# A change to a kernel

A Trainium2 kernel in raw Bass. Each change is traced through the code before it is run; then its result is given, and at the end why.

## The inputs

From the reference program:

~~~python
D_MODEL = 1024
BATCH = 1
SEQ = 512
DEPTH = 2
D_MIX = D_MODEL
CHUNK = 128
A_GROUPS = 4
A_WIDTH = D_MIX // 4
A_HEAD = A_WIDTH // A_GROUPS
B_GROUPS = 4
B_WIDTH = D_MIX // 4
CONV_W = 3
C_HEADS = 4
C_WIDTH = D_MIX // 2
C_HEAD = C_WIDTH // C_HEADS
ROPE_BASE = 10000.0
D_PROJ = 2 * A_WIDTH + 3 * B_WIDTH + 4 * C_WIDTH
D_FF = 2816
MACARON = 0.5
EPS = 1e-6
N_EVEN = (DEPTH + 1) // 2
N_ODD = DEPTH // 2
POOL_DIM = D_MODEL // 2
POOL_WINDOWS = (2, 4, 8, 16)
N_POOL_GROUPS = len(POOL_WINDOWS)
POOL_GROUP_DIM = POOL_DIM // N_POOL_GROUPS
MLA_HEADS = 8
QK_NOPE_DIM = 64
QK_ROPE_DIM = 32
QK_DIM = QK_NOPE_DIM + QK_ROPE_DIM
V_HEAD_DIM = 64
Q_LORA_RANK = 256
KV_LORA_RANK = 128
Q_BLOCK = 128
EVEN_IN_DIM = POOL_DIM + Q_LORA_RANK + KV_LORA_RANK + QK_ROPE_DIM
EVEN_MIX_DIM = POOL_DIM + MLA_HEADS * V_HEAD_DIM
LRU_WIDTH = D_MODEL
LRU_HEADS = 4
LRU_HEAD_DIM = LRU_WIDTH // LRU_HEADS
CONV_WIDTH = 4
LRU_C = 8.0
MEM_TOKENS = 256
MEM_HEADS = 4
RMS_EPS = 1e-6
def setup_inputs(seed=0):
    out = dict(first_inputs(seed))
    for name, value in second_inputs(seed + 1).items():
        if name != "x":
            out[name + "_2"] = value
    return out
def setup_inputs(seed=0):
    import zlib
    import numpy as np
    out = dict(_drawn_inputs(seed))
    spreads = {}
    factors = {'ev_norm_2': 4.138,
     'ev_pool_scale_2': 4.693,
     'ev_q_norm_2': 8.0,
     'ev_kv_norm_2': 8.0,
     'od_norm_2': 4.72,
     'od_b_rgate_2': 8.0,
     'od_b_igate_2': 8.0,
     'xa_norm_x_2': 8.0,
     'xa_norm_mem_2': 8.0,
     'ffn_norm_2': 3.138,
     'final_norm_2': 2.792}
    for name, (base, spread) in spreads.items():
        noise = np.random.default_rng([zlib.crc32(name.encode()), seed]).standard_normal(out[name].shape)
        drawn = base * np.exp(spread * noise) if base else spread * noise
        out[name] = __import__('jax').numpy.asarray(drawn.astype(out[name].dtype))
    for name, factor in factors.items():
        out[name] = (out[name] * factor).astype(out[name].dtype)
    return out
~~~

## The kernel

This version passes the check below. Parts that the changes do not touch are left out, as marked.

~~~python
from contextlib import ExitStack
import numpy as np
import concourse.bass as bass
from concourse import mybir
F32 = mybir.dt.float32
F32R = mybir.dt.float32r
I32 = mybir.dt.int32
ALU = mybir.AluOpType
ACT = mybir.ActivationFunctionType
AX = mybir.AxisListType
P = 128
SEQ = 512
D = 1024
KD = D // P
NB = SEQ // P
# ... lines 16 to 19 left out
UNIT = KD * P
SLOTS = 4
AHEAD = 2
MEM = 256
# ... lines 24 to 28 left out
NOPE = 64
ROPE = 32
QK = NOPE + ROPE
XH = 4
LRU_HEADS = 4
LRU_C = 8.0
X_UNITS = (("xq", 0), ("xq", 1), ("xk", 0), ("xv", 0), ("xk", 1), ("xv", 1), ("xq", 2), ("xq", 3), ("xk", 2), ("xv", 2),
           ("xk", 3), ("xv", 3))
X_EARLY = 3
M3_UNITS = [("m3x", t) for t in range(5)] + [("m3w", 0), ("m3x", 5), ("m3x", 6), ("m3w", 1), ("m3x", 7), ("m3w", 2),
                                              ("m3g", 0), ("m3g", 1), ("m3w", 3)] + [("m3g", t) for t in range(2, 8)]
F_STAGE = (0, 2, 3, 5, 8, 11)
# ... lines 41 to 46 left out
def column_plan():
    layer = {}
    at = 0
# ... lines 50 to 55 left out
    at = 0
    for name, n in (("first", 8), ("final1", 8), ("qn", 2), ("kvn", 1), ("pool", 4), ("od", 8),
                    ("cw", 32), ("cb", 8), ("br", 8), ("bi", 8), ("lam", 8), ("xax", 16), ("xam", 16),
                    ("ffn", 16), ("final2", 8), ("freq", 1), ("sign", 1)):
# ... lines 60 to 64 left out
def unit_order():
    out = []
    def ffn(f):
        for m in range(KF):
            out.extend([("gate", f, m), ("up", f, m)])
# ... lines 70 to 73 left out
    def memory(a):
        for kind, h in X_UNITS:
            out.extend((kind, a, h, j) for j in range(2))
        out.extend(("xo", a, m) for m in range(KD))
# ... lines 78 to 84 left out
    memory(0)
    ffn(4)
    out.extend(M3_UNITS)
    out.extend(("o3", m) for m in range(KD))
    memory(1)
    ffn(5)
# ... lines 91 to 97 stand in the diff
SHARED = {
    "m1_vector": "ga ws rot_table centred centring z0 vinv vn hinv ret_n ret_g y1h y1 rot_c rot_s rot_in rope vT gg sm "
                 "sg ret qx state gbias gm cg cg2 z cv cvR cy",
    "m1_scalar": "gelu csq vroot hroot vtok ktok silu1 rsq vtg",
    "m1_tensor": "mean var hvar vturn kturn kv1 score1 inner gturn gmix",
    "m2_vector": "acc2 angle rope_table Rn c rk rk_s rk_c rk_turned cadd kv_rstd cn q_rstd latent pads pooled ub win "
# ... lines 104 to 115 left out
    "start_vector": "zero blocks gains",
}
SEMAPHORE = {event: name for name, events in SHARED.items() for event in events.split()}
class Signals:
# ... lines 120 to 126 left out
    def tick(self, name, *event, by=1):
        of = SEMAPHORE.get(name, name)
        self.counts[of] = self.counts.get(of, 0) + by
        self.values[(name, *event)] = self.counts[of]
        return self.handle(of), by
    def at(self, name, *event):
        return self.handle(SEMAPHORE.get(name, name)), self.known[(name, *event)] if self.known else 1
class Memory:
    def __init__(self, nc, ctx):
# ... lines 136 to 140 left out
        self.raw = [sb(f"raw{r}", UNIT) for r in range(SLOTS)]
        self.whi = [sb(f"whi{r}", UNIT, F32R) for r in range(SLOTS)]
        self.wlo = [sb(f"wlo{r}", UNIT, F32R) for r in range(SLOTS)]
        self.R, self.acc = sb("R", SEQ), sb("acc", SEQ)
        self.sq = sb("sq", SEQ)
        parts = self.scoped("sum", [("lo", SEQ, F32R), ("hi", SEQ, F32R)])
        self.acc_lo, self.acc_hi = parts["lo"], parts["hi"]
        self.xs, self.sd = sb("xs", SEQ), sb("sd", SEQ)
        self.rounded_ones = sb("rounded_ones", P, F32R, side="right")
        self.ones, self.ident = sb("ones", P, side="right"), sb("ident", P, side="right")
# ... lines 151 to 154 left out
        self.bank = [ctx.enter_context(nc.psum_tensor(f"bank{n}", [P, 512], F32)) for n in range(8)]
# ... lines 156 to 228 left out
    def rc(self, name, j=0, n=1):
        return self.rcol[:, RCOL[name] + j:RCOL[name] + j + n]
    def lc(self, l, name, j=0, n=1):
        return self.lcols[l][:, LCOL[name] + j:LCOL[name] + j + n]
def seq(t, k, n=SEQ):
    return t[:, k * n:(k + 1) * n]
# ... lines 235 to 244 left out
    name, at = {6: ("xax", 0), 7: ("ffn", 0), 8: ("od", 0), 9: ("xax", 8), 10: ("ffn", 8), 11: ("final2", 0)}[i]
# ... lines 246 to 256 left out
def score_part(bank, i, a=0, b=None):
    at = SCORE_AT[i][1]
    return bank[SCORE_AT[i][0]][:, at + a:at + (WIDE[i] if b is None else b)]
def tensor_program(pe, S, M):
    bank = M.bank
    holds = {}
    ring = [0]
    def claim(b, *emptied, also=None):
        for event in holds.get(b, ()):
            pe.wait_ge(*S.at(*event))
        holds[b] = (emptied, also) if also else (emptied,)
        return bank[b]
# ... lines 269 to 271 left out
    def part(key, out, pairs, which, first, last, arrive=None):
# ... lines 273 to 281 left out
        for k in which:
            mm = pe.matmul(out, seq(lo, k, P), pairs[k][0], start=False, stop=last and k == which[-1])
        if last:
            mm.then_inc(*S.tick("used", u))
    def unit(key, out, pairs, first=True, last=True, arrive=None):
# ... lines 287 to 295 left out
        for k, (h, l) in enumerate(pairs):
            mm = pe.matmul(out, seq(lo, k, P), h, start=False, stop=last and k == len(pairs) - 1)
        mm.then_inc(*S.tick("used", u))
    gx = [(seq(M.gxh, k), seq(M.gxl, k)) for k in range(KD)]
    def high(key, out, arrive=None):
        hi = M.whi[U[key] % SLOTS]
        pe.wait_ge(*S.at("hi", U[key]))
# ... lines 303 to 307 left out
    def low(key, out):
        lo = M.wlo[U[key] % SLOTS]
        pe.wait_ge(*S.at(*low_part(U[key])))
        for k in range(KD):
            mm = pe.matmul(out, seq(lo, k, P), gx[k][0], start=False, stop=k == KD - 1)
        mm.then_inc(*S.tick("used", U[key]))
    def project(key, out, i=None):
        unit(key, out, gx, arrive=[("gx", i - 1, k) for k in range(KD)] if i is not None else None)
# ... lines 316 to 320 left out
    def open_unit(key):
        u = U[key]
# ... lines 323 to 325 left out
    def total(emptied, of, n=SEQ):
        b = claim(7, *emptied)
        return pe.matmul(b[:, 0:n], M.ones[:, :], of, start=True, stop=True)
    def norm(i):
        if i in IN_PARTS:
            b = claim(7, "root", i)
# ... lines 332 to 336 left out
        pe.wait_ge(*S.at("acc", i - 1, KD - 1))
        total(("root", i), M.acc[:, :]).then_inc(*S.tick("sum", i))
# ... lines 339 to 345 left out
    def output(kind, a, i, pairs, arrive):
        banks = []
        for m in range(X_EARLY):
            banks.append(next_bank("xs", i, m))
            part((kind, a, m), banks[m][:, :], pairs, range(0, 6), True, False, arrive if m == 0 else None)
        for m in range(X_EARLY):
# ... lines 352 to 365 stand in the diff
    def ffn(f):
        i, T = F_STAGE[f], M.f[f]
        for m in range(KF):
            project(("gate", f, m), next_bank("a", f, m)[:, :], i if m == 0 else None)
            b = next_bank("u", f, m)
            high(("up", f, m), b[:, :])
            if m == 0 and f:
                norm(i)
            low(("up", f, m), b[:, :])
# ... lines 375 to 378 left out
    def mixer1(l):
        i, T = M1_STAGE[l], M.m1[l]
        def gate_means():
            pe.wait_ge(*S.at("blocks"))
            for n in range(2):
                b = claim(4 + n, "csq", l, n)
                pe.wait_ge(*S.at("gelu", l, n))
                pe.matmul(b[:, :], M.blocks[:, :], seq(T["vg"], n), start=True, stop=True).then_inc(*S.tick("mean", l, n))
        def gate_variances():
            for n in range(2):
                b = claim(4 + n, "vroot", l, n)
# ... lines 390 to 400 left out
        def head_variance(h):
            b = claim(6 if h == C_HEADS - 1 else 4, "hroot", l, h)
            pe.wait_ge(*S.at("rsq", l, h))
            pe.matmul(b[:, :], M.ones[:, :], T["rsq"][:, :], start=True, stop=True).then_inc(*S.tick("hvar", l, h))
        for h in range(C_HEADS):
# ... lines 406 to 414 left out
            b4 = claim(4, "vtok", l, h)
            pe.wait_ge(*S.at("vT", l, h))
            pe.wait_ge(*S.at("centring", l))
            for n in range(NB):
                mm = pe.matmul(seq(b4, n, P), seq(T["vT"], n, P), T["centring"][:, :], start=True, stop=True)
            mm.then_inc(*S.tick("vturn", l, h))
            b = next_bank("gg", l, h)
            high(("m1", l, 7 + 4 * h), b[:, :])
            b6 = claim(6, "ktok", l, h)
# ... lines 424 to 431 left out
            for n in range(NB - 1):
                mm = pe.matmul(seq(b7, n, P), seq(T["ktok"], n, P), seq(T["vtok"], n, P), start=True, stop=True)
            mm.then_inc(*S.tick("kv1", l, h))
            b5 = claim(5, "sm", l, h)
            pe.wait_ge(*S.at("rope", l, h, 1))
            for n in range(NB):
                mm = pe.matmul(seq(b5, n, P), seq(T["kr"], n, P), seq(T["qr"], n, P), start=True, stop=True)
            mm.then_inc(*S.tick("score1", l, h))
# ... lines 440 to 445 left out
            for n in range(NB):
                mm = pe.matmul(seq(b4, n, P), seq(T["vtok"], n, P), seq(T["sm"], n, P), start=False, stop=n == NB - 1)
            mm.then_inc(*S.tick("inner", l, h))
# ... lines 449 to 457 left out
        for j in range(2):
            b = claim(4 + j, "gbias", l, j)
            pe.wait_ge(*S.at("vtg", l, j))
            for k in range(2):
                for n in range(NB):
                    c = j * SEQ + n * P + k * 64
                    mm = pe.matmul(b[k * 64:k * 64 + 64, n * P:(n + 1) * P], T["vtg"][:, c:c + 64],
                                   seq(T["ws"], 2 * j + k, P), start=True, stop=True)
            mm.then_inc(*S.tick("gmix", l, j))
# ... lines 467 to 472 left out
    def mixer2():
# ... lines 474 to 476 left out
        pe.wait_ge(*S.at("acc", M2_STAGE - 1, KD - 1))
# ... lines 478 to 480 left out
        pe.matmul(sums[:, :], M.epsilons[:, :], M.acc[:, :], start=False, stop=True).then_inc(*S.tick("fsum"))
# ... lines 482 to 497 left out
        for n in range(NB):
# ... lines 499 to 503 left out
            mm = pe.matmul(b[:, :], T["cl2"][:, ts], M.whi[u % SLOTS][:, wide], start=False, stop=True)
            mm.then_inc(*S.tick("kv_up", NB + n) if n < NB - 1 else S.tick("used", u))
        for j in (0, 1):
            pe.wait_ge(*S.at("latent", j))
        for half in range(2):
            u = open_unit(("qup", half))
            for e in range(4):
                b = next_bank(*(("rot_a", half), ("rot_b", half), ("qnope", half, 1), ("qnope", half, 3))[e])
                for k in range(2):
                    mm = product3(b[:, :], u, slice((2 * e + k) * P, (2 * e + k + 1) * P), T[f"ch{k}"],
                                  T[f"cl{k}"], k == 0, k == 1)
                mm.then_inc(*S.tick("q_up", half, e) if e < 3 else S.tick("used", u))
# ... lines 516 to 537 left out
        def values(h):
            turn(h, (2,))
            b = claim(6, "yf", h)
            for j in (0, 1, 3, 2):
                pe.wait_ge(*S.at("pt2", h, 1 if j == 3 else j))
                mm = pe.matmul(b[0:64, j * P:SEQ], T["V"][:, j * SEQ + h * NOPE:j * SEQ + (h + 1) * NOPE],
                               T["pt"][:, COL_AT[j]:COL_AT[j] + SEQ - j * P], start=j == 0, stop=j == 2)
            mm.then_inc(*S.tick("pv2", h))
        def pool(j):
# ... lines 547 to 549 left out
            mm = product3(b[:, :], u, slice(j * P, (j + 1) * P), seq(T["yh"], j), seq(T["yl"], j), True, True)
            mm.then_inc(*S.tick("pool_up", j) if j < 3 else S.tick("used", u))
# ... lines 552 to 603 left out
    def memory(a):
        i, T = XA_STAGE[a], M.xa[a]
        mp = [(seq(T["mh"], k, MEM), seq(T["ml"], k, MEM)) for k in range(KD)]
        def token_norm():
            b = claim(7, "root", i)
            pe.wait_ge(*S.at("acc", i - 1, KD - 1))
            for n in range(NB):
                mm = pe.matmul(b[:, n:n + 1], seq(M.acc, n, P), M.ones[:, 0:1], start=True, stop=True)
            mm.then_inc(*S.tick("sum", i))
        def query(h, j):
            project(("xq", a, h, j), next_bank("Ql", a, h, j)[:, :], i if h == 0 and j == 0 else None)
        def key(h, j):
            unit(("xk", a, h, j), next_bank("Kl", a, h, j)[:, 0:MEM], mp)
        def value(h, j, banks):
# ... lines 618 to 626 left out
            for t in range(2):
                for k in range(4):
                    at = (4 * j + k) * MEM + t * P
                    mm = pe.matmul(banks[t][:, 0:MEM], T["mh"][:, at:at + P], seq(lo, k, MEM), start=False,
                                   stop=j == 1 and k == 3)
            mm.then_inc(*S.tick("used", u))
        def value_banks(h):
            return [next_bank("Vl", a, h, t) for t in range(2)]
        def scores(h):
# ... lines 636 to 639 left out
            for n in range(NB):
                b = claim(4 + n // 2, "exp3", a, h, n + 1) if n % 2 == 0 else b
                out = seq(b, n % 2, MEM)
                for j in range(2):
# ... lines 644 to 646 left out
                    mm = pe.matmul(out, T[f"Ql{x}"][:, ts], seq(T[f"Kh{x}"], j, MEM), start=False, stop=j == 1)
                if n % 2:
                    mm.then_inc(*S.tick("score3", a, h, n // 2))
# ... lines 650 to 658 left out
        def attend(h):
            x = h % 2
            for j in range(2):
# ... lines 662 to 665 left out
                for s in range(2):
# ... lines 667 to 669 left out
                    mm = pe.matmul(b[:, :], T[f"Vl{x}"][:, cols], seq(T["pth"], s), start=False, stop=s == 1)
                mm.then_inc(*S.tick("pv3", a, h, j))
        b = claim(6, "mroot", a)
        pe.wait_ge(*S.at("macc", a, 2))
        pe.matmul(b[:, 0:MEM], M.ones[:, :], T["msq"][:, 0:MEM], start=True, stop=True).then_inc(*S.tick("msum", a))
# ... lines 675 to 715 left out
        part(("xo", a, 0), banks[0][:, :], pairs, range(4, 6), False, False, arrive)
        banks.append(next_bank("xs", i, 1))
        part(("xo", a, 1), banks[1][:, :], pairs, range(0, 6), True, False)
        attend(XH - 1)
        banks.append(next_bank("xs", i, 2))
        part(("xo", a, 2), banks[2][:, :], pairs, range(0, 6), True, False)
        for m in range(X_EARLY):
            part(("xo", a, m), banks[m][:, :], pairs, range(6, KD), False, True, arrive if m == 0 else None)
        for m in range(X_EARLY, KD):
            unit(("xo", a, m), next_bank("xs", i, m)[:, :], pairs)
    def mixer3():
        T = M.m3
        def gate_products(h):
# ... lines 729 to 731 left out
            for o in range(4):
                b = claim(4 + o, "sig", h, o)
                for k in range(2):
                    mm = product3(b[:, :], u, slice((2 * o + k) * P, (2 * o + k + 1) * P), seq(T[f"xh{n}"], k),
                                  seq(T[f"xl{n}"], k), k == 0, k == 1)
                if o == 1:
                    mm.then_inc(*S.tick("half_gates", h))
            mm.then_inc(*S.tick("used", u))
# ... lines 740 to 766 left out
        for m in range(2):
            part(("o3", m), banks[m][:, :], pairs, range(4, 6), False, False, arrive if m == 0 else None)
        banks.append(next_bank("xs", M3_STAGE, 2))
        part(("o3", 2), banks[2][:, :], pairs, range(0, 6), True, False)
        for m in range(X_EARLY):
            part(("o3", m), banks[m][:, :], pairs, range(6, KD), False, True, arrive if m == 0 else None)
# ... lines 773 to 778 stand in the diff
        ffn(2 * l)
        mixer1(l)
        ffn(2 * l + 1)
    mixer2()
    memory(0)
    ffn(4)
# ... lines 785 to 788 left out
def scalar_program(act, S, M, T_in):
    bank = M.bank
    def split_hi(u):
        if u >= NU:
# ... lines 793 to 797 left out
        act.activation(M.whi[r][:, :], M.raw[r][:, :], ACT.Copy).then_inc(*S.tick("hi", u))
    def ahead(key):
        split_hi(U[key] + AHEAD)
    def root(i):
        act.wait_ge(*S.at("sum", i))
        act.wait_ge(*(S.at("rstd", i - 1) if i else S.at("acc", -1, KD - 1)))
        act.activation(M.sd[:, :], bank[7][:, :], ACT.Sqrt, bias=EPS, scale=1.0 / D).then_inc(*S.tick("root", i))
    def residual(i, keys):
        per, gain = len(keys) // KD, gain_after(M, i)
        if i == M3_STAGE - 1:
            act.wait_ge(*S.at("hidden", 4, KF - 1))
            act.dma_start(M.m3["pos"][:, :], T_in["pos"]).then_inc(*S.tick("pos3", by=16))
        if i == M2_STAGE - 1:
            act.wait_ge(*S.at("hidden", 3, KF - 1))
            act.dma_start(M.m2["rsin"][:, :].bitcast(I32), T_in["pos"]).then_inc(*S.tick("pos2", by=16))
        for m in range(KD):
# ... lines 814 to 816 left out
            if i == M3_STAGE - 1 and m == 2:
                act.wait_ge(*S.at("lam", "ready"))
                act.activation(M.m3["lt"][:, 0:8], M.m3["lt"][:, 0:8], ACT.Exp, scale=-1.0).then_inc(*S.tick("lam_exp"))
            if i == M2_STAGE - 1 and m == 2:
                for name in ("rsin", "rcos"):
                    act.wait_ge(*S.at("angle", name))
                    act.activation(M.m2[name][:, :], M.m2[name][:, :], ACT.Sin).then_inc(*S.tick("sin", name))
            if i + 1 in XA_STAGE and m == 3:
# ... lines 825 to 830 stand in the diff
            if i < F_STAGE[5]:
                act.activation(seq(M.gxh, m), seq(M.x, m), ACT.Copy, scale=gain(m)).then_inc(*S.tick("gxh", i, m))
            if i == M2_STAGE - 1:
# ... lines 834 to 850 stand in the diff
        for m in range(KF):
            ahead(("gate", f, m))
            if m == 0 and not f:
                root(i)
            ahead(("up", f, m))
            if m == 0 and f:
# ... lines 857 to 862 left out
    def mixer1(l):
        i, T = M1_STAGE[l], M.m1[l]
        act.wait_ge(*S.at("gx", i - 1, KD - 1))
        for t, src in ((T["ct"], T_in["cos"]), (T["sn"], T_in["sin"]), (T["dk"], T_in["decay"]),
                       (T["ws"], T_in["ws"][l]), (T["bs"], T_in["bs"][l])):
            act.dma_start(t[:, :], src).then_inc(*S.tick("tables", l, by=16))
# ... lines 869 to 882 left out
        for n in range(2):
            act.wait_ge(*S.at("var", l, n))
            act.activation(seq(T["vtg"], n), bank[4 + n][:, :], ACT.Sqrt, bias=EPS, scale=1.0 / 64).then_inc(
                *S.tick("vroot", l, n))
        def head_root(h):
# ... lines 888 to 890 left out
            act.activation(T["inv"][:, :], bank[6 if h == C_HEADS - 1 else 4][:, :], ACT.Sqrt, bias=EPS,
                           scale=1.0 / P).then_inc(*S.tick("hroot", l, h))
        for h in range(C_HEADS):
# ... lines 894 to 901 left out
            act.activation(T["vtok"][:, :], bank[4][:, :], ACT.Copy).then_inc(*S.tick("vtok", l, h))
# ... lines 903 to 905 left out
            act.activation(T["ktok"][:, :], bank[6][:, 0:3 * P], ACT.Copy, scale=T["dk"][:, 8 * P + h:8 * P + h + 1]).then_inc(
# ... lines 907 to 915 left out
        for j in range(2):
            act.wait_ge(*S.at("gturn", l, j))
            act.activation(seq(T["vtg"], j), bank[6 + j][:, :], ACT.Copy).then_inc(*S.tick("vtg", l, j))
# ... lines 919 to 925 left out
    def mixer2():
        T = M.m2
        act.wait_ge(*S.at("gx", M2_STAGE - 1, KD - 1))
        act.dma_start(T["inv"][:, :], T_in["invcnt"]).then_inc(*S.tick("inv2", by=16))
        ahead(("m2", 0))
        act.wait_ge(*S.at("fsum"))
        act.wait_ge(*S.at("acc", M2_STAGE - 1, KD - 1))
        act.activation(M.sq[:, :], bank[6][:, :], ACT.Sqrt, bias=EPS * EPS, scale=1.0 / D).then_inc(*S.tick("Rn_root"))
# ... lines 934 to 942 left out
        act.activation(seq(T["Q"], 0), bank[7][:, :], ACT.Sqrt, bias=EPS, scale=1.0 / P).then_inc(*S.tick("kvroot"))
        ahead(("m2", 1))
        act.wait_ge(*S.at("cn", 2))
        act.activation(T["ch2"][:, :], seq(T["Q"], 6), ACT.Copy).then_inc(*S.tick("ch", 2))
        act.wait_ge(*S.at("qsum"))
        act.activation(seq(T["Q"], 1), bank[7][:, :], ACT.Sqrt, bias=EPS, scale=0.5 / P).then_inc(*S.tick("qroot"))
        ahead(("m2", 4))
        for j in range(2):
            act.wait_ge(*S.at("cn", j))
            act.activation(T[f"ch{j}"], seq(T["Q"], 4 + j), ACT.Copy).then_inc(*S.tick("ch", j))
        ahead(("kvup",))
        for pair in range(MLA_HEADS // 2):
            act.wait_ge(*S.at("kv_up", pair))
            act.activation(T["K"][0:64, 2 * pair * SEQ:(2 * pair + 1) * SEQ], bank[h_bank(pair)][0:64, :],
                           ACT.Copy).then_inc(*S.tick("knope", pair))
        for n in range(NB):
            act.wait_ge(*S.at("kv_up", NB + n) if n < NB - 1 else S.at("used", U[("kvup",)]))
            act.activation(seq(T["V"], n), bank[5 + n % 2][:, :], ACT.Copy).then_inc(*S.tick("V", n))
        ahead(("qup", 0))
        def pooled_hi(j):
            act.wait_ge(*S.at("pool_in", j))
            act.activation(seq(T["yh"], j), M.sd[:, :], ACT.Copy).then_inc(*S.tick("pooled_hi", j))
        def pool_hi(j):
            act.wait_ge(*(S.at("pool_up", j) if j < 3 else S.at("used", U[("poolw",)])))
            act.activation(seq(T["yh"], j), bank[p_bank(j)][:, :], ACT.Copy, scale=M.rc("pool", j)).then_inc(
# ... lines 968 to 970 left out
        for half in range(2):
# ... lines 972 to 974 left out
            for e in range(4):
                h, b, rows = half * 4 + e, bank[q_bank(half, 2 + e // 2)], slice(e % 2 * 64, e % 2 * 64 + 64)
                if e % 2 == 0:
                    act.wait_ge(*S.at("q_up", half, 2) if e == 0 else S.at("used", U[("qup", half)]))
                act.activation(T["Q"][0:64, h * SEQ:(h + 1) * SEQ], b[rows, :], ACT.Copy).then_inc(
                    *S.tick("qnope", half, e))
        scale = QK ** -0.5
        def exponential(h, i):
            n = h % 2
            act.wait_ge(*S.at("mx2", h, i // 3))
            act.activation(T[f"pr{n}"][:, ROW_AT[i]:ROW_AT[i] + WIDE[i]], score_part(bank, i), ACT.Exp,
                           bias=T[f"mx{n}"][:, i:i + 1], scale=scale, accum_out=T[f"sums{n}"][:, i:i + 1]).then_inc(
                *S.tick("exp2", h, i))
        def turned(h, n):
# ... lines 989 to 991 left out
            act.activation(T["pt"][:, to:to + cols], bank[b][:, at:at + cols], ACT.Copy).then_inc(*S.tick("pt2", h, j))
        def keep_values(h):
# ... lines 994 to 997 left out
            act.activation(M.acc[n * 64:n * 64 + 64, :], bank[6][0:64, :], ACT.Copy).then_inc(*S.tick("yf", h))
# ... lines 999 to 1032 left out
    def load_memory(a):
        act.dma_start(M.xa[a]["mem"][:, :].rearrange("p (k t) -> p k t", k=KD),
                      T_in["memT"].rearrange("(k p) t -> p k t", p=P)).then_inc(*S.tick("mem", a, by=16))
    def memory(a):
        i, T = XA_STAGE[a], M.xa[a]
        half = KD * MEM // 2
        def query_hi(h, j):
            act.wait_ge(*S.at("used", U["xq", a, h, j]))
            if h > 1:
                act.wait_ge(*S.at("score3", a, h - 2, 1))
            act.activation(seq(T[f"Qh{h % 2}"], j), bank[BANK["q", a, h, j]][:, :], ACT.Copy).then_inc(
# ... lines 1044 to 1069 left out
        def normalise(h):
            act.wait_ge(*S.at("recip3", a, h))
            for n in range(NB):
                rows = seq(T[f"pr{h % 2}"], n, MEM)
                act.activation(rows, rows, ACT.Copy, scale=T[f"sums{h % 2}"][:, n:n + 1]).then_inc(
                    *S.tick("pn3_act", a, h, n))
        def turned_hi(h):
            if h:
                act.wait_ge(*S.at("pv3", a, h - 1, 1))
            for s in range(2):
                act.wait_ge(*S.at("turn3", a, h, s))
                act.activation(seq(T["pth"], s), bank[6 + s][:, :], ACT.Copy).then_inc(*S.tick("pt3h", a, h, s))
        def y_hi(h):
            for j in range(2):
                act.wait_ge(*S.at("pv3", a, h, j))
                act.activation(seq(T["yh"], 2 * h + j), bank[BANK["y", a, h, j]][:, :], ACT.Copy).then_inc(
# ... lines 1086 to 1088 left out
        act.activation(T["Rm"][:, :], bank[6][:, 0:MEM], ACT.Sqrt, bias=EPS, scale=1.0 / D).then_inc(*S.tick("mroot", a))
# ... lines 1090 to 1092 left out
        act.activation(T["rows"][:, 0:NB], bank[7][:, 0:NB], ACT.Sqrt, bias=EPS, scale=1.0 / D).then_inc(*S.tick("root", i))
        ahead(("xq", a, 1, 0))
        for n in range(2):
            act.wait_ge(*S.at("mem_n", a, 4 * n + 3))
            act.activation(T["mh"][:, n * half:(n + 1) * half], T["mem"][:, n * half:(n + 1) * half], ACT.Copy).then_inc(
# ... lines 1098 to 1156 left out
    def mixer3():
        T = M.m3
        def first_tap(t):
            act.wait_ge(*S.at("xp", t))
            act.wait_ge(*S.at("xp0", t % 2))
            act.activation(seq(T["xc"], t), T[f"xp{t % 2}"][:, 1:1 + SEQ], ACT.Identity, bias=M.rc("cb", t),
                           scale=M.rc("cw", t)).then_inc(*S.tick("cv3_first", t))
        def conv_hi(t):
            h, j = t // 2, t % 2
            act.wait_ge(*S.at("cv3", t, 2))
            if h > 1:
                act.wait_ge(*S.at("used", U[("m3w", h - 2)]))
            act.activation(seq(T[f"xh{h % 2}"], j), seq(T["xc"], t), ACT.Copy).then_inc(*S.tick("xh", t))
        def gates(h):
            if h:
                act.wait_ge(*S.at("w", h - 1))
            for o in range(4):
                if o in (0, 2):
                    act.wait_ge(*(S.at("used", U[("m3w", h)]) if o else S.at("half_gates", h)))
                if o == 2 and h > 1:
                    act.wait_ge(*S.at("drive", h - 2))
                act.activation(seq(T[f"ii{h % 2}" if o // 2 else "rr"], o % 2), bank[4 + o][:, :], ACT.Sigmoid,
                               bias=M.rc("bi" if o // 2 else "br", 2 * h + o % 2)).then_inc(*S.tick("sig", h, o))
        def decays(h):
# ... lines 1181 to 1184 left out
            act.activation(T["aa"][:, :], T["rr"][:, :], ACT.Exp, scale=-1.0).then_inc(*S.tick("decayed", h))
# ... lines 1186 to 1193 left out
        def y_hi(t):
            act.wait_ge(*S.at("gated", t))
            act.activation(seq(T["yh"], t), seq(T["xc"], t), ACT.Copy).then_inc(*S.tick("y4h", t))
# ... lines 1197 to 1251 left out
        gelu(6)
        ahead(("o3", 0))
        y_hi(6)
        gelu(7)
        y_hi(7)
# ... lines 1257 to 1263 stand in the diff
    fresh()
    for l in range(DEPTH):
        ffn(2 * l)
        mixer1(l)
        ffn(2 * l + 1)
    mixer2()
    memory(0)
    ffn(4)
    mixer3()
    memory(1)
    ffn(5)
# ... lines 1275 to 1282 stand in the diff
    def __init__(self):
        self.n = 0
    def next(self):
        self.n += 1
        return (self.n - 1) % 4
    def many(self, n):
        return [self.next() for _ in range(n)]
def bank_plan():
# ... lines 1291 to 1297 left out
    for l in range(DEPTH):
        ffn(2 * l)
        residual(F_STAGE[2 * l])
# ... lines 1301 to 1308 left out
        residual(F_STAGE[2 * l + 1])
# ... lines 1310 to 1319 left out
    for a in range(2):
        if a:
            ffn(4)
            residual(F_STAGE[4])
# ... lines 1324 to 1329 left out
        order += [(kind, h, j) for h in range(2) for kind in "kv" for j in range(2)]
        for h in range(2):
            order += [("q", 2 + h, 0), ("q", 2 + h, 1), ("y", h, 0), ("y", h, 1)]
        order += [(kind, h, j) for h in (2, 3) for kind in "kv" for j in range(2)] + [("y", 2, 0), ("y", 2, 1)]
        for kind, h, j in order:
            out[kind, a, h, j] = ring.next()
# ... lines 1336 to 1347 left out
def vector_program(dve, S, M):
    bank = M.bank
    def at_bank(*key):
        return bank[BANK[key]]
    def rstd(i):
        dve.wait_ge(*S.at("root", i))
        dve.reciprocal(M.R[:, :], M.sd[:, :]).then_inc(*S.tick("rstd", i))
    def used(*key):
        return S.at("used", U[key])
    def scale_x(m):
        dve.scalar_tensor_tensor(seq(M.x, m), seq(M.x, m), M.rc("final1", m), M.R[:, :], ALU.mult, ALU.mult).then_inc(
            *S.tick("x_scaled", m))
    def rope_angles():
# ... lines 1361 to 1369 left out
        dve.tensor_scalar(angle, angle, M.rc("freq"), None, ALU.mult).then_inc(*S.tick("angle", 1))
# ... lines 1371 to 1427 left out
    def unit_lo(key):
        u = U[key]
        r = u % SLOTS
        dve.wait_ge(*S.at("hi", u))
        dve.tensor_tensor(M.wlo[r][:, :], M.raw[r][:, :], M.whi[r][:, :].bitcast(F32), ALU.subtract).then_inc(
            *S.tick("lo_by_vector", u))
    def memory_squares(a, n):
        sq, cols = M.xa[a]["msq"], 4 * MEM >> n
        dve.wait_ge(*(S.at("macc", a, n - 1) if n else S.at("msq", a)))
        dve.tensor_tensor(sq[:, 0:cols], sq[:, 0:cols], sq[:, cols:2 * cols], ALU.add).then_inc(*S.tick("macc", a, n))
    def residual(i, last, scale):
        gain = gain_after(M, i)
        dve.wait_ge(*(S.at("y2", KD - 1) if i == M2_STAGE else S.at("sum", i)))
        dve.memset(M.acc[:, :], 0.0).then_inc(*S.tick("acc", i, -1))
        if i == M2_STAGE - 1:
            dve.wait_ge(*S.at("hidden", 3, KF - 1))
            dve.memset(M.R[:, :], 0.0).then_inc(*S.tick("acc2", -1))
        for m in range(KD):
# ... lines 1446 to 1453 left out
            if i == M2_STAGE - 1 and m == 4:
                dve.wait_ge(*S.at("sin", "rsin"))
                dve.tensor_scalar(M.m2["rsin"][:, :], M.m2["rsin"][:, :], M.rc("sign"), None, ALU.mult).then_inc(
                    *S.tick("rope_table"))
            dve.wait_ge(*used(*last(m)))
            dve.wait_ge(*S.at("acc", i, m - 1))
# ... lines 1460 to 1467 left out
            dve.scalar_tensor_tensor(seq(M.x, m), at_bank("xs", i, m)[:, :], scale, seq(M.x, m), ALU.mult,
# ... lines 1469 to 1471 left out
            if i == F_STAGE[5]:
                if m < KD - 1:
                    dve.wait_ge(*S.at("sq", i, m))
                    dve.tensor_tensor(M.acc[:, :], M.acc[:, :], M.sq[:, :], ALU.add).then_inc(*S.tick("acc", i, m))
# ... lines 1476 to 1479 left out
            dve.wait_ge(*S.at("sq", i, m))
            if m == KD - 1 and i + 1 in IN_PARTS:
                dve.tensor_tensor(M.acc_hi[:, :], M.acc[:, :], M.sq[:, :], ALU.add).then_inc(*S.tick("acc_hi", i + 1))
            dve.tensor_tensor(M.acc[:, :], M.acc[:, :], M.sq[:, :], ALU.add).then_inc(*S.tick("acc", i, m))
            if m == KD - 1 and i + 1 in IN_PARTS:
                dve.wait_ge(*S.at("acc_hi", i + 1))
                dve.wait_ge(*S.at("acc", i, m))
                dve.tensor_tensor(M.acc_lo[:, :], M.acc[:, :], M.acc_hi[:, :].bitcast(F32), ALU.subtract).then_inc(
                    *S.tick("acc_lo", i + 1))
            if i == M2_STAGE - 1:
                dve.wait_ge(*S.at("acc2", m - 1))
                dve.wait_ge(*S.at("sq2", m))
                dve.tensor_tensor(M.R[:, :], M.R[:, :], M.sd[:, :], ALU.add).then_inc(*S.tick("acc2", m))
    def fresh():
        dve.wait_ge(*S.at("rcol"))
        for m in range(KD):
# ... lines 1496 to 1501 stand in the diff
                dve.wait_ge(*S.at("acc", -1, m - 1))
            dve.tensor_tensor(M.acc[:, :], M.acc[:, :], M.squares[m][:, :],
                              ALU.add).then_inc(*S.tick("acc", -1, m))
    def ffn(f):
        i, T = F_STAGE[f], M.f[f]
        for m in range(KF):
# ... lines 1508 to 1510 left out
            dve.wait_ge(*used("gate", f, m))
            if m:
                dve.wait_ge(*S.at("silu", f, m - 1))
            dve.tensor_tensor(T["a"][:, :], at_bank("a", f, m)[:, :], M.R[:, :], ALU.mult).then_inc(*S.tick("a", f, m))
            dve.wait_ge(*used("up", f, m))
            if m:
                dve.wait_ge(*S.at("hidden", f, m - 1))
            dve.tensor_tensor(T["u"][:, :], at_bank("u", f, m)[:, :], M.R[:, :], ALU.mult).then_inc(*S.tick("u", f, m))
# ... lines 1519 to 1527 left out
    def mixer1(l):
# ... lines 1529 to 1534 left out
        dve.wait_ge(*S.at("fill", "ones"))
        dve.wait_ge(*S.at("masks", "ident"))
        dve.wait_ge(*S.at("masks", "causal"))
        dve.scalar_tensor_tensor(T["centring"][:, :], M.ones[:, :], -1.0 / P, M.ident[:, :], ALU.mult, ALU.add).then_inc(
            *S.tick("centring", l))
        dve.memset(T["z"][:, 0:2], 0.0).then_inc(*S.tick("z0", l))
        for j in range(4):
# ... lines 1542 to 1552 left out
            dve.tensor_tensor(T["ga"][:, :], at_bank("ga", l, j)[:, :], M.R[:, :], ALU.mult).then_inc(*S.tick("ga", l, j))
# ... lines 1554 to 1558 left out
            if j == 1:
                dve.tensor_tensor(T["ct"][:, :], T["ct"][:, :], M.R[:, :], ALU.mult).then_inc(*S.tick("rot_table", l))
                dve.tensor_tensor(T["sn"][:, :], T["sn"][:, :], M.R[:, :], ALU.mult).then_inc(*S.tick("rot_table", l))
# ... lines 1562 to 1594 left out
        for h in range(C_HEADS):
# ... lines 1596 to 1598 left out
            dve.tensor_tensor(T["vT"][:, :], at_bank("vT", l, h)[:, :], M.R[:, :], ALU.mult).then_inc(*S.tick("vT", l, h))
# ... lines 1600 to 1611 left out
            dve.tensor_tensor(T["ga"][:, :], at_bank("gg", l, h)[:, :], M.R[:, :], ALU.mult).then_inc(*S.tick("gg", l, h))
# ... lines 1613 to 1647 left out
        def conv_gate(j):
# ... lines 1649 to 1651 left out
            dve.tensor_tensor(cg[:, :], at_bank("cg", l, j)[:, :], M.R[:, :], ALU.mult).then_inc(*S.tick("cg", l, j))
            dve.wait_ge(*S.at("cg", l, j))
            dve.tensor_tensor(cg[:, :], cg[:, :], M.R[:, :], ALU.mult).then_inc(*S.tick("cg2", l, j))
        def conv(j):
# ... lines 1656 to 1665 left out
            dve.tensor_tensor(cg[:, :], cg[:, :], M.R[:, :], ALU.mult).then_inc(*S.tick("cvR", l, j))
# ... lines 1667 to 1679 left out
    def mixer2():
# ... lines 1681 to 1780 left out
        scale = QK ** -0.5
# ... lines 1782 to 1861 left out
    def memory(a):
        i, T = XA_STAGE[a], M.xa[a]
        scale = (D // XH) ** -0.5
# ... lines 1865 to 1985 left out
    def mixer3():
        T = M.m3
        sp8, cut = T["sp8"], T["cut"]
        def x_in(t):
# ... lines 1990 to 1994 left out
            dve.tensor_tensor(xp[:, 4:], at_bank("xp", t)[:, :], M.R[:, :], ALU.mult).then_inc(*S.tick("xp", t))
# ... lines 1996 to 2034 left out
        def branch_in(t):
# ... lines 2036 to 2038 left out
            dve.tensor_tensor(seq(T["ga"], t % 2), at_bank("m3ga", t)[:, :], M.R[:, :], ALU.mult).then_inc(
# ... lines 2040 to 2125 left out
    dve.memset(M.sd[:, 0:64], 0.0).then_inc(*S.tick("zero"))
    dve.wait_ge(*S.at("zero"))
    dve.wait_ge(*S.at("fill", "blocks"))
    dve.tensor_copy(M.blocks[0:64, 64:P], M.sd[0:64, 0:64]).then_inc(*S.tick("blocks"))
    dve.tensor_copy(M.blocks[64:P, 0:64], M.sd[64:P, 0:64]).then_inc(*S.tick("blocks"))
# ... lines 2131 to 2145 left out
    ffn(5)
    dve.wait_ge(*S.at("root", 12))
    dve.reciprocal(M.sd[:, NB:2 * NB], M.sd[:, 0:NB]).then_inc(*S.tick("rstd", 12))
    dve.wait_ge(*S.at("rstd", 12))
    dve.wait_ge(*S.at("xs", 11, KD - 1))
    for n in range(NB):
# ... lines 2152 to 2158 stand in the diff
    for name, t in (("ones", M.ones), ("rounded_ones", M.rounded_ones.bitcast(F32)), ("blocks", M.blocks), ("causal", M.causal)):
        pool.memset(t[:, :], 1.0).then_inc(*S.tick("fill", name))
    pool.memset(M.ident[:, :], 0.0).then_inc(*S.tick("fill", "ident"))
    pool.wait_ge(*S.at("fill", "ident"))
    pool.affine_select(out=M.ident[:, :], in_=M.ident[:, :], compare_op=ALU.not_equal, fill=1.0, base=0,
                       pattern=[[-1, P]], channel_multiplier=1).then_inc(*S.tick("masks", "ident"))
# ... lines 2165 to 2170 left out
                       pattern=[[1, P]], channel_multiplier=-1).then_inc(*S.tick("masks", "causal"))
    for u in range(NU):
        if u in BY_VECTOR:
            continue
        r = u % SLOTS
# ... lines 2176 to 2191 stand in the diff
        sp.dma_start(M.raw[r][:, :], T_in["stream"][u]).then_inc(*S.tick(f"loaded{r}", u, by=16))
        if u == U[("m2", 7)]:
            sp.wait_ge(*S.at("rk_turned"))
            sp.dma_start(M.m2["K"][64:96, :].rearrange("p (h t) -> p h t", h=MLA_HEADS),
                         seq(M.m2["Q"], 7)[64:96, :][:, None, :].to_broadcast([32, MLA_HEADS, SEQ])).then_inc(
                *S.tick("kr2", by=16))
            turned_queries(0)
# ... lines 2199 to 2206 stand in the diff
    with ExitStack() as ctx:
        S, M = Signals(nc, ctx, known), Memory(nc, ctx)
        sync_program(nc.sync, S, M, T_in)
        pool_program(nc.gpsimd, S, M)
        tensor_program(nc.tensor, S, M)
        scalar_program(nc.scalar, S, M, T_in)
# ... lines 2213 to 2221 left out
def stream(i):
    def pairs(a, b):
        return np.stack([m_tiles(a), m_tiles(b)], 1).reshape(-1, P, UNIT)
    zero = np.zeros((2, P, UNIT), np.float32)
# ... lines 2226 to 2243 left out
    pw = np.concatenate([i["ev_pool_w_2"][0].transpose(1, 0, 2).reshape(P, 512), zero[0][:, 0:512]], 1)
# ... lines 2245 to 2253 left out
    def xa(l):
# ... lines 2255 to 2257 left out
        of = {"xq": q, "xk": kv[0:8], "xv": v}
        return [of[kind][2 * h:2 * h + 2] for kind, h in X_UNITS] + [m_tiles(i["xa_w_o_2"][l])]
# ... lines 2260 to 2280 left out
    at = np.arange(P)
# ... lines 2282 to 2292 left out
def kernel(**inputs):
# ... lines 2294 to 2315 left out
    def program(known):
        nc = bacc.Bacc("TRN2", target_bir_lowering=False, num_devices=1)
        T_in = {k: nc.dram_tensor(k, a.shape, mybir.dt.from_np(a.dtype), kind="ExternalInput").ap()
                for k, a in arrays.items()}
        T_in["outT"] = nc.dram_tensor("outT", (D, SEQ), F32, kind="ExternalOutput").ap()
# ... lines 2321 to 2325 left out
~~~

## The check

Each version is built for the chip and then run in the instruction-level simulator with its race detector on. The run must end, and the outputs must be finite and agree with the reference within bounds. A version can fail by a data race, a semaphore race, a deadlock, NaN or inf, wrong values, a read of memory that it has not written, or a refusal by the build. The simulator fills memory that was never written with NaN and refuses most reads of bytes that still belong to an earlier tile. The race detector takes semaphore waits and drains, with what follows from them, as order. Queue order serves between TensorE's matmuls and transposes, except in the row-tile case below; on another engine it does not order a compute instruction's write after an earlier compute instruction's read, whatever the distance. It also counts as data races, when nothing orders them, two engines on one PSUM bank and 32-partition quadrant, reads included; two matmuls from different row tiles of one tiling mode into one bank and quadrant; and two Pool instructions in which different Q7 cores both read or both write the same 16 partitions, the cores being counted from each operand's start partition. A wait on an engine's compute instruction covers its earlier compute instructions. Most reads of SBUF or PSUM bytes last written under another tensor's name are refused, padding included.

## Change 1, to the kernel above

~~~diff
--- before.py
+++ after.py
@@ -91,7 +91,7 @@
     return {key: n for n, key in enumerate(out)}
 U = unit_order()
 NU = len(U)
-BY_VECTOR = {U[key] for key in M3_UNITS[2:]} | {U[kind, a, h, j] for kind in ("xk", "xv") for a in range(2)
+BY_VECTOR = {U["gate", 0, 0], U["up", 0, 0]} | {U[key] for key in M3_UNITS[2:]} | {U[kind, a, h, j] for kind in ("xk", "xv") for a in range(2)
                                                 for h in range(XH) for j in range(2)}
 def low_part(u):
     return ("lo_by_vector" if u in BY_VECTOR else "lo", u)
@@ -352,14 +352,21 @@
             part((kind, a, m), banks[m][:, :], pairs, range(6, KD), False, True, arrive if m == 0 else None)
         for m in range(X_EARLY, KD):
             unit((kind, a, m), next_bank("xs", i, m)[:, :], pairs)
+    def keep_clock(spare, n):
+        for _ in range(n):
+            pe.matmul(spare[:, 0:P], M.ones[:, :], M.ones[:, :], start=True, stop=True)
     def last_norm():
         b = claim(7, "root", 12)
+        spare = claim(5)
         pe.wait_ge(*S.at("acc", 11, KD - 2))
+        for n in range(NB):
+            pe.matmul(b[:, n:n + 1], seq(M.acc, n, P), M.ones[:, 0:1], start=n == 0, stop=False)
+        keep_clock(spare, 4)
         pe.wait_ge(*S.at("sq", 11, KD - 1))
         for n in range(NB):
-            pe.matmul(b[:, n:n + 1], seq(M.acc, n, P), M.ones[:, 0:1], start=True, stop=False)
-            mm = pe.matmul(b[:, n:n + 1], seq(M.sq, n, P), M.ones[:, 0:1], start=False, stop=True)
+            mm = pe.matmul(b[:, n:n + 1], seq(M.sq, n, P), M.ones[:, 0:1], start=False, stop=n == NB - 1)
         mm.then_inc(*S.tick("sum", 12))
+        keep_clock(spare, 5)
         b = claim(6, "xo")
         pe.wait_ge(*S.at("spread"))
         pe.matmul(b[:, :], M.ones[:, :], M.R[:, :], start=True, stop=True).then_inc(*S.tick("last_rstd"))
@@ -773,6 +780,7 @@
         for m in range(X_EARLY, KD):
             unit(("o3", m), next_bank("xs", M3_STAGE, m)[:, :], pairs)
     pe.wait_ge(*S.at("fill", "ones"))
+    keep_clock(bank[7], 16)
     pe.wait_ge(*S.at("masks", "ident"))
     pe.wait_ge(*S.at("masks", "causal"))
     for l in range(DEPTH):
@@ -825,6 +833,9 @@
                 a = XA_STAGE.index(i + 1)
                 act.wait_ge(*S.at("mem", a))
                 act.activation(M.xa[a]["msq"][:, :], M.xa[a]["mem"][:, :], ACT.Square).then_inc(*S.tick("msq", a))
+            if i == F_STAGE[5] and m == KD - 1:
+                for t in range(2):
+                    act.activation(seq(M.x, t), seq(M.x, t), ACT.Copy, scale=M.rc("final2", t)).then_inc(*S.tick("xgain", t))
             act.wait_ge(*S.at("xs", i, m))
             act.wait_ge(*S.at("acc", i, m - 1))
             act.activation(M.sq[:, :], seq(M.x, m), ACT.Square).then_inc(*S.tick("sq", i, m))
@@ -834,17 +845,20 @@
                 act.wait_ge(*S.at("acc2", m - 1))
                 act.activation(M.sd[:, :], seq(M.x, m), ACT.Square, scale=M.rc("final1", m)).then_inc(*S.tick("sq2", m))
     def fresh():
+        act.wait_ge(*S.at("zero"))
+        act.activation(M.sd[:, 64:65], M.sd[:, 0:1], ACT.Copy).then_inc(*S.tick("warm"))
         act.wait_ge(*S.at("rcol"))
         for m in range(KD):
             act.wait_ge(*S.at(f"x_tile{m}"))
             act.activation(seq(M.gxh, m), seq(M.x, m), ACT.Copy, scale=M.rc("first", m)).then_inc(
                 *S.tick("gxh_act", m))
-            if m == KD // 2:
+            if m == 1:
                 split_hi(0)
         split_hi(1)
         for m in range(KD):
             if m == 0:
                 act.wait_ge(*S.at("blocks"))
+                act.wait_ge(*S.at("warm"))
             act.activation(M.squares[m][:, :], seq(M.x, m), ACT.Square).then_inc(*S.tick("sq", -1, m))
     def ffn(f):
         i, T = F_STAGE[f], M.f[f]
@@ -1257,7 +1271,7 @@
         ahead(("o3", 1))
         load_memory(1)
         residual(M3_STAGE, [("o3", m) if m > 1 else None for m in range(KD)])
-    for m in range(0, KD, 2):
+    for m in (0, 1, 3, 5):
         act.dma_start(seq(M.x, m), T_in["xT"][m * P:(m + 1) * P, :]).then_inc(*S.tick(f"x_tile{m}", by=16))
     for l in range(DEPTH):
         act.dma_start(M.lcols[l][:, :], T_in["lcols"][l]).then_inc(*S.tick("lcols", by=16))
@@ -1275,8 +1289,10 @@
     act.wait_ge(*S.at("sum", 12))
     act.wait_ge(*S.at("rstd", 11))
     act.activation(M.sd[:, 0:NB], bank[7][:, 0:NB], ACT.Sqrt, bias=EPS, scale=1.0 / D).then_inc(*S.tick("root", 12))
-    for m in range(0, KD, 2):
-        act.wait_ge(*S.at("xo", m))
+    act.wait_ge(*S.at("last_rstd"))
+    act.activation(M.sq[:, :], bank[6][:, :], ACT.Copy).then_inc(*S.tick("rows12"))
+    for m in (2, 4, 6, 0):
+        act.wait_ge(*(S.at("xo", m) if m > 1 else S.at("xo_pool", m)))
         act.dma_start(T_in["outT"][m * P:(m + 1) * P, :], seq(M.x, m)).then_inc(*S.tick("out_act", by=16))
     act.wait_ge(*S.at("out_act"))
 class Ring:
@@ -1496,6 +1512,9 @@
             dve.wait_ge(*S.at("gxh_act", m))
             dve.scalar_tensor_tensor(seq(M.gxl, m), seq(M.x, m), M.rc("first", m), seq(M.gxh, m).bitcast(F32), ALU.mult,
                                      ALU.subtract).then_inc(*S.tick("gx", -1, m))
+            if m == 5:
+                unit_lo(("gate", 0, 0))
+        unit_lo(("up", 0, 0))
         for m in range(1, KD):
             dve.wait_ge(*S.at("sq", -1, m))
             if m > 1:
@@ -2152,7 +2171,7 @@
         dve.tensor_scalar(seq(M.R, n, P), M.ident[:, :], M.sd[:, NB + n:NB + n + 1], None, ALU.mult).then_inc(
             *S.tick("spread"))
     dve.wait_ge(*S.at("last_rstd"))
-    for m in range(KD):
+    for m in range(2, KD):
         dve.scalar_tensor_tensor(seq(M.x, m), seq(M.x, m), M.rc("final2", m), bank[6][:, :], ALU.mult,
                                  ALU.mult).then_inc(*S.tick("xo", m))
 def pool_program(pool, S, M):
@@ -2176,16 +2195,21 @@
         pool.wait_ge(*S.at("hi", u))
         pool.tensor_tensor(M.wlo[r][:, :], M.raw[r][:, :], M.whi[r][:, :].bitcast(F32), ALU.subtract).then_inc(
             *S.tick("lo", u))
+    pool.wait_ge(*S.at("rows12"))
+    for m in range(2):
+        pool.wait_ge(*S.at("xgain", m))
+        pool.tensor_tensor(seq(M.x, m), seq(M.x, m), M.sq[:, :], ALU.mult).then_inc(*S.tick("xo_pool", m))
 def sync_program(sp, S, M, T_in):
     sp.dma_start(M.rcol[:, :], T_in["rcols"]).then_inc(*S.tick("rcol", by=16))
-    for m in range(1, KD, 2):
+    sp.dma_start(M.raw[0][:, :], T_in["stream"][0]).then_inc(*S.tick("loaded0", 0, by=16))
+    for m in (2, 4, 6, 7):
         sp.dma_start(seq(M.x, m), T_in["xT"][m * P:(m + 1) * P, :]).then_inc(*S.tick(f"x_tile{m}", by=16))
     def turned_queries(half):
         sp.wait_ge(*S.at("rot_q", half))
         for e in range(4):
             sp.dma_start(M.m2["Q"][64:96, (half * 4 + e) * SEQ:(half * 4 + e + 1) * SEQ],
                          M.m2["rot"][32 * e:32 * e + 32, 0:SEQ]).then_inc(*S.tick(f"qr{half}", e, by=16))
-    for u in range(NU):
+    for u in range(1, NU):
         r = u % SLOTS
         if u >= SLOTS:
             sp.wait_ge(*S.at(*low_part(u - SLOTS)))
@@ -2199,8 +2223,8 @@
         if u == U[("poolw",)]:
             sp.wait_ge(*S.at("kr2"))
             turned_queries(1)
-    for m in range(1, KD, 2):
-        sp.wait_ge(*S.at("xo", m))
+    for m in (3, 5, 7, 1):
+        sp.wait_ge(*(S.at("xo", m) if m > 1 else S.at("xo_pool", m)))
         sp.dma_start(T_in["outT"][m * P:(m + 1) * P, :], seq(M.x, m)).then_inc(*S.tick("out_sp", by=16))
     sp.wait_ge(*S.at("out_sp"))
 def build(nc, T_in, known):
~~~

### Trace

1. The diff, hunk by hunk.
- `BY_VECTOR` gains units 0 and 1 (`gate`/`up`, f=0, m=0). Their low parts move from Pool to the Vector engine, onto the `lo_by_vector` semaphore.
- `last_norm` now claims bank 5 as a spare, adds `keep_clock` matmuls, and sums `M.acc` into bank 7 columns 0..3 before `M.sq`.
- 16 warm-up matmuls go into bank 7 at the start.
- Scalar `residual`, last stage, m=7: x tiles 0 and 1 are scaled in place by `final2` (`xgain`).
- Scalar `fresh`: a one-column copy into `M.sd` (`warm`); `split_hi(0)` moves to m=1.
- The x loads are redistributed: Scalar takes tiles 0, 1, 3, 5.
- Scalar tail: bank 6 is copied to `M.sq` (`rows12`), and the output order changes.
- Vector `fresh`: two `unit_lo` calls.
- Vector tail: the `xo` loop starts at m=2.
- Pool tail: x tiles 0 and 1 times `M.sq` (`xo_pool`).
- Sync: stream unit 0 is loaded right after `rcol`, then tiles 2, 4, 6, 7; the stream loop starts at 1; the outputs are 3, 5, 7, 1.

2. Do the start-up loads still cover everything once? Scalar loads {0,1,3,5} and Sync {2,4,6,7}, so all eight x tiles arrive once, each on its own `x_tile{m}` semaphore. Unit 0 is ticked on `loaded0` before the loop, and the loop covers 1..NU-1. Units below `SLOTS` have no reuse wait, so nothing is lost by hoisting unit 0.

3. Can the moved low parts deadlock? The Vector engine reaches `unit_lo(("gate", 0, 0))` after m=5 and waits for `hi` of unit 0. Scalar issues that at m=1, needing `loaded0`. `unit_lo(("up", 0, 0))` waits for `hi` of unit 1, which Scalar issues after its loop of eight `gxh` copies; the shown waits in that loop are on `x_tile{m}` only. The Vector engine's `sq` waits come later. No cycle appears. Pool skips both units through `if u in BY_VECTOR: continue`, and both the tensor queue and Sync select the event by `low_part`. The interior of `split_hi` (lines 793 to 797) is left out.

4. The `warm` copy reads `M.sd[:, 0:1]` after `S.at("zero")`, so column 0 holds 0.0 from `dve.memset(M.sd[:, 0:64], 0.0)`. It writes column 64, outside the columns that the `blocks` copies read (0:64). Before the squares, Scalar waits on both `blocks` and `warm`, which covers any sharing of those bytes with the squares. DVE issues `zero` before its `fresh`-independent start work and does not wait on Scalar for it.

5. The 16 early matmuls write bank 7 columns 0:128 from `M.ones`, after `S.at("fill", "ones")`. Later bank 7 users are TensorE matmuls first, in queue order, and readers wait for `sum`. This adds no second engine to the bank.

6. Does the new accumulation in `last_norm` keep its partial sums? The n=0 `acc` matmul has `start=True`, clearing the written bits of bank 7 on all four quadrants. Columns 1, 2, 3 come with `start=False`, find clear bits and overwrite; the four `sq` matmuls find set bits and add. That is the Trainium skill's PSUM idiom of clearing only with the first matmul in the bank. The idle matmuls between go to bank 5, so they cannot clear bank 7. `M.acc` is final at `acc`, 11, 6, since the last stage only adds for `m < KD - 1`; tile 7 comes through `M.sq`.

7. `claim(5)` waits on the previous holder's event, then stores an empty tuple. An empty event would break a later claim of bank 5, but `last_norm` ends the tensor work and only bank 6 is claimed after it. Nothing reads the spare.

8. `xgain`: does Scalar overwrite x tiles 0 and 1 before its own squares have read them? At m=6 Scalar has waited for `acc`, 11, 5, which the Vector engine issues after `sq`, 11, 5. A wait on an engine's compute instruction covers its earlier compute instructions, so the squares of tiles 0 and 1 are complete. The Vector engine's writes are covered by `xs`, 11, 0 and 1. The norm has already taken unscaled squares, so the factor is applied once: the Vector loop now skips those tiles.

9. `M.sq` as the target of `rows12`: TensorE read it for `sum`, 12, on which Scalar waits before the root; the Vector adds up to m=6 are covered by `acc`, 11, 6, awaited before the last square. Pool waits for `rows12` and `xgain`, and reads and writes SBUF only, which is legal for it. Each output DMA waits for `xo` or `xo_pool`.

10. Who reads bank 6 at the end? TensorE writes it and ticks `last_rstd`. Scalar: `act.wait_ge(*S.at("last_rstd"))`, then `act.activation(M.sq[:, :], bank[6][:, :], ACT.Copy)`. Vector: `dve.wait_ge(*S.at("last_rstd"))`, then for m=2..7 a `scalar_tensor_tensor` with `bank[6][:, :]` as its second tensor. Both read all 128 partitions and 512 columns, thus the same bank in all four quadrants.

11. Is any order between those two readers available? The Vector loop has no wait on `rows12`; m=2, m=5 and m=7 run alike with no wait inside. Scalar waits for `xo`, 2 only after its bank 6 copy, so no Vector read precedes the copy by a wait. Pool alone waits on `rows12`, and feeds only the output DMAs through `xo_pool`. Thus the copy and all six Vector reads are unordered, released by the same tick. The Trainium skill's PSUM page says ScalarE read against VectorE read on one bank and quadrant raises `PSUM_COLLISION`, and the race detector here counts reads. Before the change only the Vector engine read bank 6 after `last_rstd` in the printed tail.

12. Ranking. The start-up, accumulation and in-place scaling steps close on printed lines. Four new semaphore names are added; the count already in use is not printed, so no fault rests on it. The bank 6 overlap exists on every schedule, because no wait separates the two engines. The forecast is a data race in the final scaling: the Scalar copy of bank 6 against the Vector engine's `xo` reads.

Verdict before the run: it fails with a data race (chance of passing: 4 in 100).

### Result

The version failed with a data race.

~~~text
PsumBankConflict: PSUM bank conflict (core 0): Activation READ(bank6) and the earlier DVE READ(bank6) both use PSUM bank 6, partitions 0-31, and nothing orders them: the earlier instruction is DVE instruction #1828 and engine Activation is only synchronized with DVE instructions through #1822.
Prior Instruction I-27224 : DVE TensorScalarPtr out=[dt.float32@x_set+3584:[[4096, 128], [1, 512]]] in=[dt.float32@x_set+3584:[[4096, 128], [1, 512]], dt.float32@rcol_set+150:[[153, 128], [1, 1]], dt.float32@bank6_set:[[512, 128], [1, 512]]] op0=AluOpType.mult reverse0=False op1=AluOpType.mult reverse1=False apply_transpose=False is_tensor_scalar_addr=False is_scalar_tensor_tensor=True is_tensor_tensor_scan=False negate_second_output=False  update:S[xo]++1
Current Instruction I-22941 : ACT Activation wait:S[last_rstd]>=1 out=[dt.float32@sq_set:[[512, 128], [1, 512]]] in=[dt.float32@bank6_set:[[512, 128], [1, 512]], 0, 1, 0] func=ActivationFunctionType.Copy  update:S[rows12]++1
~~~

## Trying a fix

Step 11 found this fault. The Activation READ is the `rows12` copy of `bank6`; DVE #1828 is the `xo` read for tile 7 (3584 = 7 × 512). Activation knows DVE only through #1822, just before the six reads. The missing order is a Vector wait on `rows12`.

~~~diff
--- before.py
+++ after.py
@@ -2172,4 +2172,5 @@
             *S.tick("spread"))
     dve.wait_ge(*S.at("last_rstd"))
+    dve.wait_ge(*S.at("rows12"))
     for m in range(2, KD):
         dve.scalar_tensor_tensor(seq(M.x, m), seq(M.x, m), M.rc("final2", m), bank[6][:, :], ALU.mult,
~~~

All six Vector reads of bank 6 now follow the completed Scalar copy. The copy needs only `last_rstd` and earlier events, never `xo`, so the wait closes no cycle. The event already has a semaphore, so no count changes. The Pool products and output DMAs may be reached only now; their waits on `xgain`, `rows12` and `xo_pool` look complete. A fault there, or in the final comparison, is the remaining risk and seems small. Chance of passing: 91 in 100.

The patched version passed the check.

The run confirms that one Vector wait on `rows12` removes the reported conflict and that no further fault shows behind it; the patched version was not run on a chip. This cures the fault: the Scalar copy ends before the Vector engine reads bank 6. It gives up the overlap of that copy with the six `xo` scalings, and keeps all other lines of the change. Its other hunks passed together, so none is proven alone.

## Why change 1 failed

Two engines that use one PSUM bank and 32-partition quadrant need an order between them, even when both only read. The rule comes from the check and the message. Before the change the Vector engine alone read bank 6 after `last_rstd`, and that tick ordered its reads after the TensorE write.

A chip would be harmed too when the reads overlap. The Trainium skill's PSUM page lists ScalarE-read with VectorE-read among the pairs that raise `PSUM_COLLISION`, with colliding readers mostly getting wrong data.

The trace in hindsight. The forecast was right, by the true cause. Steps 10 and 11 decided it.

Step 5 is too narrow where it says that the readers of bank 7 wait for `sum`: printed reads of that bank in `mixer1` and `mixer2` wait for other TensorE ticks, such as `gturn` and `qsum`. Its conclusion stands. Step 12 says that the overlap "exists on every schedule"; what holds on every schedule is the missing order, while the reads may or may not coincide. Step 12 also says that the start-up steps close on printed lines, but step 3 rests in part on the interior of `split_hi`, which is not printed.

Step 3 left the interior of `split_hi` open because those lines are not printed, and step 12 left the semaphore total open. The patched version keeps the start-up order, the shared `start` in bank 7, the in-place `xgain` and the Pool tail, so its pass settles those doubts for the simulator.

To carry over. When a change gives a second engine a read of a PSUM bank, list every access to that bank and quadrant by the other engines, whichever semaphore releases it, and look for an order between it and the new read: overlapping reads of one bank and quadrant by ScalarE and VectorE collide just as a write and a read do.
